# A change to a kernel

A Trainium2 kernel in raw Bass. Each change is traced through the code before it is run; then its result is given, and at the end why.

## The inputs

From the reference program:

~~~python
D_MODEL = 2048
BATCH = 1
SEQ = 128
DEPTH = 1
DEC_BATCH = 1
DEC_SEQ = 256
PAST_LEN = 128
GRID_W = 64
D_MIX = D_MODEL
GLA_WIDTH = D_MIX // 2
GLA_HEADS = 4
GLA_DV = GLA_WIDTH // GLA_HEADS
GLA_DK = GLA_DV // 2
GLA_KDIM = GLA_HEADS * GLA_DK
GLA_RANK = 16
GLA_TAU = 16.0
GLA_CHUNK = 64
HY_WIDTH = D_MIX - GLA_WIDTH
HY_ORDER = 2
HY_SHORT = 3
HY_BANDS = 16
HY_PE_DIM = 1 + 2 * HY_BANDS
HY_FILTER_HIDDEN = 64
HY_TARGET = 1e-2
HY_FAST_PCT = 0.3
HY_SLOW_PCT = 1.5
N_GROUPS = 4
EXP_PER_GROUP = 4
N_EXPERTS = N_GROUPS * EXP_PER_GROUP
TOP_K_IN_GROUP = 2
D_EXPERT = D_MODEL // 4
N_IN_COLS = 2 * GLA_KDIM + 2 * GLA_WIDTH + 2 * GLA_RANK + (HY_ORDER + 1) * HY_WIDTH
EPS = 1e-6
kernel_name = 'hybrid_gla_hyena_hmoe_diffusion_step'
~~~

The reference program's inputs, by name, type and shape:

~~~text
x_prompt: float32 [1, 128, 2048]
x_sample: float32 [1, 256, 2048]
c: float32 [1, 2048]
state_gla_fwd: float32 [1, 1, 4, 128, 256]
state_gla_bwd: float32 [1, 1, 4, 128, 256]
c_ctx: float32 [2048]
w_ada: float32 [1, 2048, 12288]
b_ada: float32 [1, 12288]
g_pre_mix: float32 [1, 2048]
g_post_mix: float32 [1, 2048]
g_pre_ffn: float32 [1, 2048]
g_post_ffn: float32 [1, 2048]
w_in: float32 [1, 2048, 6176]
w_dec_f: float32 [1, 16, 512]
b_dec_f: float32 [1, 512]
w_dec_b: float32 [1, 16, 512]
b_dec_b: float32 [1, 512]
g_gla: float32 [1, 256]
hy_conv_w: float32 [1, 3, 3072]
hy_conv_b: float32 [1, 3072]
hy_w1: float32 [1, 33, 64]
hy_b1: float32 [1, 64]
hy_w2: float32 [1, 64, 64]
hy_b2: float32 [1, 64]
hy_w3: float32 [1, 64, 4096]
hy_freq: float32 [1, 64]
hy_bias: float32 [1, 2, 1024]
g_hy: float32 [1, 1024]
w_out: float32 [1, 2048, 2048]
w_router_grp: float32 [1, 2048, 4]
b_router_grp: float32 [1, 4]
w_router_exp: float32 [1, 2048, 16]
b_router_exp: float32 [1, 16]
w_exp_gate: float32 [1, 16, 2048, 512]
w_exp_up: float32 [1, 16, 2048, 512]
w_exp_down: float32 [1, 16, 512, 2048]
~~~

## The kernel

This version passes the check below. Parts that the changes do not touch are left out, as marked.

~~~python
import math
from contextlib import ExitStack
import numpy as np
import concourse.bass as bass
from concourse import mybir
F32 = mybir.dt.float32
I32 = mybir.dt.int32
ALU = mybir.AluOpType
ACT = mybir.ActivationFunctionType
AX = mybir.AxisListType
P = 128
D = 2048
KT = D // P
SEQ, DEC = 128, 256
NT = (SEQ + DEC) // P
TOK = NT * P
COND = [0, 1, 1]
HEADS, DK, DV, CHUNK = 4, 128, 256, 64
# ... lines 19 to 22 left out
HALF = HYW // 2
# ... lines 24 to 26 left out
NE = NG * EPG
DE = 512
EPS = 1e-6
NCOL = 512
COL_Q, COL_K, COL_V, COL_G = 0, 512, 1024, 2048
COL_LR, COL_HY = 3072, 3104
SLOT = 4096
RING = 3
BLK = 64
MAXB = NE + (2 * TOK - 2) // BLK
# ... lines 37 to 86 left out
        self.e, self.step, self.n, self.last = eng, step_sem, {}, None
    def op(self, ins, sem=None):
        sem = self.step if sem is None else sem
        ins.then_inc(sem, 1)
        self.n[sem.name] = self.n.get(sem.name, 0) + 1
        self.last = (sem, self.n[sem.name])
    def sync(self):
        self.e.wait_ge(*self.last)
ARENA = 26112
MIX = 6144
AT_ARENA = RING * SLOT
AT_HT = AT_ARENA + ARENA
AT_MOD = AT_HT + KT * TOK
AT_GAIN = AT_MOD + 6 * NCOL
# ... lines 101 to 103 left out
def build(nc, T):
    ctx = ExitStack()
    with ctx:
# ... lines 107 to 109 left out
        def S(name):
            if name not in sems:
                sems[name] = ctx.enter_context(nc.semaphore(name))
            return sems[name]
# ... lines 114 to 117 left out
        mod = mem[:, AT_MOD:AT_GAIN].rearrange("p (q n) -> p q n", q=6)
# ... lines 119 to 123 left out
        attm = sb("attm", [P, 2, 2, P])
        sT = sb("sT", [P, KT, 32])
        modT = sb("modT", [P, 2, 2, KT])
        colA = sb("colA", [P, 50])
        colB = sb("colB", [P, 96])
        hdn = sb("hdn", [P, TOK])
        stat = sb("stat", [P, 64])
# ... lines 131 to 148 left out
        ps = ctx.enter_context(nc.psum_tensor("ps", [P, 8, NCOL], F32))
# ... lines 150 to 174 left out
        Pb = [region(MIX + 3072 * d, HEADS, TOK) for d in range(2)]
        Bb = [region(MIX + 1536 + 3072 * d, HEADS, TOK) for d in range(2)]
        ksT = [region(2 * MIX + 1536 * d, NT, HEADS * DK) for d in range(2)]
        vtm = region(2 * MIX + 3072, NT, HEADS * DV)
        gtm = region(3 * MIX, NT, HEADS * DV)
        Sst = region(21504, 2, 6, DV)
        zx = region(0, 3, NT, HALF)
        hyT = region(4608, 4, TOK)
# ... lines 183 to 186 left out
        temps = [fs[:, 0, :], fs[:, 1, :], fs[:, 2, :], region(15104, HALF), region(15616, HALF), region(17920, HALF)]
        odd_rows = [temps[3], ff[:, 1, 1, :]]
# ... lines 189 to 215 left out
        junk = region(25600, DV)
# ... lines 217 to 229 left out
        gate_dram = nc.dram_tensor("gate_rows", [2, D], F32).ap()
        x_rows = [T["x_prompt"][0], T["x_sample"][0, 0:P], T["x_sample"][0, P:2 * P]]
        out_rows = [T["y_prompt"][0], T["y_sample"][0, 0:P], T["y_sample"][0, P:2 * P]]
        uses, used = {}, {b: [] for b in range(8)}
# ... lines 234 to 236 left out
        def wait_read(eng, reader, key):
            eng.wait_ge(S(f"free_{reader}{uses[key][0]}"), nth_read(reader, key))
        def take(pe, bank, key, readers=("dve",)):
            assert key not in uses, key
            if used[bank]:
                for r in uses[used[bank][-1]][1]:
                    wait_read(pe, r, used[bank][-1])
            uses[key] = (bank, readers, len(used[bank]) + 1)
            used[bank].append(key)
        def filled(key):
            return S(f"full{uses[key][0]}")
        def read(eng, key):
            bank, _, nth = uses[key]
            eng.wait_ge(S(f"full{bank}"), nth)
            return bank
        def freed(reader, key):
            return S(f"free_{reader}{uses[key][0]}")
# ... lines 254 to 256 left out
        def next_slot(pe, src):
            i = len(loads)
            slot = i % RING if i < KT else (i - KT + 1) % 2
            nth = 1 + sum(n == slot for n, _ in loads)
            loads.append((slot, src))
            pe.wait_ge(S(f"ring{slot}"), 16 * nth)
            return slot_view(slot).rearrange("p (k n) -> p k n", k=8)
        def slot_done(ins, key=None):
            if key is None:
                n = 1 + sum(s is S("ring_used") for s, _ in released)
                ins.then_inc(S("ring_used"), 1)
                released.append((S("ring_used"), n))
            else:
                ins.then_inc(filled(key), 1)
                released.append((filled(key), uses[key][2]))
        def w_block(w, row0, col0):
            return w[row0:row0 + 8 * P, col0:col0 + NCOL].rearrange("(k p) n -> p k n", p=P)
        w_ada, w_in, w_out = T["w_ada"][0], T["w_in"][0], T["w_out"][0]
        SCAN = [[(0, None, 0), (1, 0, 1), (2, 2, 3), (3, 3, 4), (4, 4, 5)],
                [(1, None, 0), (0, 0, 1), (5, 2, 3), (4, 3, 4), (3, 4, 5)]]
# ... lines 277 to 289 stand in the diff
        def piece_src(n):
            q, a, b = chunk_place(n // PIECES)
            rows = n % PIECES * 4 * P
            cols = q * D + 2 * a * NCOL
            return w_ada[rows:rows + 4 * P, cols:cols + 2 * NCOL].rearrange("(k p) (j c) -> p k j c", p=P, c=NCOL)[
                :, :, :, b * 256:(b + 1) * 256]
# ... lines 296 to 315 stand in the diff
        @block.tensor
        def _(pe):
            mm, tr = nc.tensor.matmul, nc.tensor.transpose
# ... lines 319 to 321 left out
            tr(ps[:, 5, 0:50], rowsA, ident[0:50, 0:50]).then_inc(filled("colA"), 1)
            pe.wait_ge(S("in_rowsB"), 32)
            take(pe, 4, "colB")
            tr(ps[:, 4, 0:96], rowsB, ident[0:96, 0:96]).then_inc(filled("colB"), 1)
            pe.wait_ge(S("in_mlp"), 16 * 9)
            take(pe, 3, "hid1")
# ... lines 328 to 336 stand in the diff
                        r = 32 * (2 * a + j)
# ... lines 338 to 344 stand in the diff
                ada_at[0] += 1
                w = next_slot(pe, w_ada[k * P:(k + 1) * P, third * SLOT:(third + 1) * SLOT])
                for n in range(8):
                    bank, j = ADA_BANK + n // 4, n % 4
# ... lines 349 to 353 left out
                    if k == KT - 1 and n == 3:
                        m.then_inc(filled(key), 1)
                slot_done(m, key if k == KT - 1 else None)
            def x_turn(kt):
# ... lines 358 to 360 left out
                m.then_inc(filled(f"xT{kt}"), 1)
            pe.wait_ge(S("sT_ready"), 2)
            for k in range(KT):
                ada_step()
                if k == KT - 8:
                    pe.wait_ge(S("hid_ready"), 1)
                    take(pe, 3, "hid2")
                    mm(ps[:, 3, 0:TOK], w2s, ftmp[0:HID, 1, :], start=True, stop=True).then_inc(filled("hid2"), 1)
# ... lines 369 to 372 left out
            def mod_columns(q, bank):
# ... lines 374 to 376 left out
                m.then_inc(filled(f"modT{q}"), 1)
            wait_read(pe, "dve", ADA_KEYS[0])
# ... lines 379 to 385 stand in the diff
                    bk = f"{key}_{m_}"
                    if kh == 0:
# ... lines 388 to 390 left out
                    for k in range(8):
# ... lines 392 to 394 left out
                        if kind == "fm":
                            m = mm(ps[:, banks[m_], 0:TOK], v[:, k, m_ * P:(m_ + 1) * P], hT[:, kk, :],
                                   start=(kk == 0), stop=(kk == KT - 1))
# ... lines 398 to 406 stand in the diff
                for kh in range(2):
                    project_half(key, kind, w, col0, kh, readers, None, banks)
# ... lines 409 to 415 left out
            m.then_inc(filled("lr"), 1)
            wait_read(pe, "act", "lr")
            pe.wait_ge(S("in_dec"), 128)
            for d in range(2):
                for h in range(HEADS):
                    take(pe, 4 + h % 2, f"la{d}{h}", ("act", "dve"))
                    mm(ps[:, 4 + h % 2, 0:TOK], wdec[:, d, h * DK:(h + 1) * DK], lrT,
                       start=True, stop=True).then_inc(filled(f"la{d}{h}"), 1)
# ... lines 424 to 426 left out
            for d in range(2):
                pe.wait_ge(S("ks_ready"), d + 1)
                for t in range(NT):
                    take(pe, 4 + t % 2, f"ks{d}{t}", ("act",))
                    for h in range(HEADS):
# ... lines 432 to 438 stand in the diff
                for i in range(5):
# ... lines 440 to 487 stand in the diff
            def filter_taps(ho):
# ... lines 489 to 491 left out
                for t in range(NT):
                    for d in range(2):
                        half, key = slice(HID * d, HID * (d + 1)), f"f{ho}{t}{d}"
                        take(pe, (7, 4, 5, 6, 7, 4)[2 * t + d], key)
                        mm(ps[:, uses[key][0], :], hdn[half, t * P:(t + 1) * P], w3[half, :], start=True,
                           stop=True).then_inc(filled(key), 1)
            def filter_norms(ho):
                pe.wait_ge(S("absf_ready"), NT * (ho + 1))
                for s, tiles in enumerate(TILES):
# ... lines 501 to 503 left out
                    m.then_inc(filled(f"norm{ho}{s}"), 1)
            def filter_spectrum(ho):
                if ho == 0:
                    pe.wait_ge(S("in_dft"), 16)
                for t, table, row, bank in ((0, COS, 0, 4), (0, SIN, 1, 7), (1, COS, 2, 5), (2, COS_ODD, 3, 6),
                                            (1, SIN, 4, 0), (2, SIN_ODD, 5, 1)):
                    pe.wait_ge(S("fsd_ready"), 2 * NT * ho + 2 * t + 1 + table % 2)
                    transform(fs[:, t, :] if table % 2 == 0 else ff[:, t, 0, :], table, f"G{ho}{row}", bank,
                              ("act",) if t == 2 else ("dve",))
            def conv_ahead(ho):
                if ho % 2:
                    wait_read(pe, "dve", f"c{ho - 1}2")
                else:
                    wait_read(pe, "act", f"zx{ho // 2}0{NT - 1}")
# ... lines 518 to 520 left out
            def conv_back(ho):
                for t in range(NT):
                    pe.wait_ge(S("Y_ready"), 6 * ho + 2 * t + 2)
                    take(pe, 4 + t, f"c{ho}{t}")
                    for i in range(2):
# ... lines 526 to 546 stand in the diff
                for kt in range(8):
                    bank = banks[kt % 2]
# ... lines 549 to 554 left out
                    m.then_inc(filled(f"yT{g}{kt}"), 1)
# ... lines 556 to 560 left out
            out_half(0, 0)
# ... lines 562 to 568 stand in the diff
            for nb in (2, 3):
                if nb == 3:
# ... lines 571 to 574 left out
            for t in range(NT):
                pe.wait_ge(S("x2_scaled"), t + 1)
                for g in range(4):
                    key, bank = f"h2T{t}{g}", (0, 1, 2, 4)[g]
# ... lines 579 to 582 left out
                    m.then_inc(filled(key), 1)
# ... lines 584 to 591 left out
            m.then_inc(filled("routerT"), 1)
            def turn_back(t):
                for g in range(4):
                    key, bank = f"h2{t}{g}", (0, 1, 2, 4)[g]
# ... lines 596 to 888 left out
        def _(act):
# ... lines 890 to 912 left out
            def roots(col, n, width):
                a.sync()
                s = stat[:, col:col + n]
                a.op(A(s, s, ACT.Sqrt, bias=stat[:, 62:63], scale=1.0 / width), S("rms"))
# ... lines 917 to 928 left out
            def copy_out(key, dst, func=ACT.Copy):
                b = read(act, key)
                n = dst.shape[-1]
                a.op(A(dst, ps[:, b, 0:n], func), freed("act", key))
# ... lines 933 to 953 left out
            for i in range(2):
                for t in range(NT):
                    copy_out(f"v{i}_{t}", vtm[:, t, i * NCOL:(i + 1) * NCOL])
# ... lines 957 to 1001 stand in the diff
                    b = read(act, key)
# ... lines 1003 to 1010 left out
            def h_columns2(t):
                for g in (0, 2):
                    b = read(act, f"h2T{t}{g}")
                    for i in range(4):
                        kt = 4 * g + i
                        a.op(A(hT[:, kt, t * P:(t + 1) * P], ps[:, b, i * P:(i + 1) * P], ACT.Identity,
                               bias=modT[:, 0, COND[t], kt:kt + 1], scale=modT[:, 1, COND[t], kt:kt + 1]),
# ... lines 1018 to 1026 left out
            for nb in range(4):
                for t in range(NT):
# ... lines 1029 to 1034 left out
                    a.op(A(h_tm[:, t, nb * NCOL:(nb + 1) * NCOL], ps[:, b, :], ACT.Square,
                           accum_out=stat[:, c:c + 1]), freed("act", key))
# ... lines 1037 to 1087 left out
        def _(dve):
# ... lines 1089 to 1091 left out
            def inverse_roots(col, n):
                rms_n[0] += 1
                dve.wait_ge(S("rms"), rms_n[0])
                v.op(ve.reciprocal(stat[:, col:col + n], stat[:, col:col + n]))
                v.sync()
# ... lines 1097 to 1101 left out
            def sine_argument(key, bcol, n_rows):
# ... lines 1103 to 1114 left out
                v.op(ve.scalar_tensor_tensor(out=u, in0=n, scalar=-TWO_PI_LO, in1=u, op0=ALU.mult, op1=ALU.add))
                v.sync()
# ... lines 1117 to 1132 stand in the diff
                    return
                v.sync()
                g = gain[:, {1: 0, 2: 1, 4: 2, 5: 3}[q], :]
                if q % 3 == 1:
                    v.op(ve.scalar_tensor_tensor(out=mod[:, q, :], in0=mod[:, q, :], scalar=1.0, in1=g, op0=ALU.add,
# ... lines 1138 to 1166 stand in the diff
            sine_argument("hid2", 1, P)
            mod_row(0)
# ... lines 1169 to 1178 left out
            for kt in range(KT):
                for c, toks in ((0, slice(0, SEQ)), (1, slice(SEQ, TOK))):
# ... lines 1181 to 1187 stand in the diff
                    wait_read(dve, "act", f"la{d}{h}")
                    v.op(ve.tensor_scalar(Pb[d][:, h, :], ps[:, b, 0:TOK], colA[:, 42 + 4 * d + h:43 + 4 * d + h], 0.0,
# ... lines 1190 to 1193 left out
            for d in range(2):
# ... lines 1195 to 1197 left out
                for h in range(HEADS):
                    s = slice(None, None, (1, -1)[d])
                    v.op(ve.tensor_tensor_scan(Bb[d][:, h, s], reset[:, :], Pb[d][:, h, s], 0.0, ALU.mult, ALU.add))
# ... lines 1201 to 1207 stand in the diff
                dve.wait_ge(S("decay_exp"), 3 * (d + 1))
                v.op(ve.tensor_copy(decs[:, d, :, :].rearrange("p h c -> p (h c)"), chunks(Pb[d])[:, :, LAST[d]]))
                v.sync()
                v.op(ve.scalar_tensor_tensor(out=Pb[d], in0=qf, scalar=DK ** -0.5, in1=Pb[d], op0=ALU.mult,
# ... lines 1212 to 1222 stand in the diff
                        dve.wait_ge(S("state_out"), 32 * h)
                    if i == 2:
                        dve.wait_ge(S("in_s0"), 32 * (h + 1))
                    for d in range(2):
                        c, old, new = SCAN[d][i]
                        key = f"upd{h}{i}{d}"
                        upd, sem = ps[:, read(dve, key), 0:DV], freed("dve", key)
                        if old is None:
                            v.op(ve.tensor_copy(Sst[:, d, new, :], upd), sem)
                        else:
                            v.op(ve.scalar_tensor_tensor(out=Sst[:, d, new, :], in0=Sst[:, d, old, :],
# ... lines 1234 to 1239 stand in the diff
                    v.op(ve.copy_predicated(attm[:, t % 2, d, :], masks[:, d, :], ps[:, b, d * P:(d + 1) * P]),
                         freed("dve", f"att{h}{t}") if d == 1 else None)
            def gate_output(h, t):
# ... lines 1243 to 1259 stand in the diff
                    u, y = ps[:, b, 0:TOK], hyT[:, m_, :]
                    uw = u[:, SEQ:TOK].rearrange("p (r s) -> p r s", s=CHUNK)
                    yw = y[:, SEQ:TOK].rearrange("p (r s) -> p r s", s=CHUNK)
                    for tap, w in ((0, colB[:, c:c + 1]), (2, colB[:, 48 + c:49 + c])):
                        to = lambda n: slice(1, n) if tap == 0 else slice(0, n - 1)
                        fr = lambda n: slice(0, n - 1) if tap == 0 else slice(1, n)
                        v.op(ve.scalar_tensor_tensor(out=y[:, to(SEQ)], in0=u[:, fr(SEQ)], scalar=w, in1=y[:, to(SEQ)],
                                                     op0=ALU.mult, op1=ALU.add))
                        v.op(ve.scalar_tensor_tensor(out=yw[:, :, to(CHUNK)], in0=uw[:, :, fr(CHUNK)], scalar=w,
                                                     in1=yw[:, :, to(CHUNK)], op0=ALU.mult, op1=ALU.add),
                             freed("dve", key) if tap == 2 else None)
                        if tap == 0:
                            v.sync()
            def filter_sums(ho, meanwhile):
                dve.wait_ge(S("in_decay"), 16 * (ho // 2 + 1))
                for t in range(NT):
                    for d in range(2):
                        key = f"f{ho}{t}{d}"
                        b = read(dve, key)
                        v.op(ve.tensor_tensor(ff[:, t, d, :], ps[:, b, :], decay[:, t, :], ALU.mult), freed("dve", key))
                v.sync()
                dve.sem_inc(S("taps_read"), 1)
                for t in range(NT):
                    dve.wait_ge(S("abs_done"), 2 * (NT * ho + t + 1))
                    v.op(ve.tensor_tensor(fs[:, t, :], fs[:, t, :], Gs[:, t, :], ALU.add), S("absf_ready"))
                v.op(ve.memset(ff[0:1, 0:2, 1, :], 0.0))
                v.sync()
                meanwhile()
                dve.wait_ge(filled(f"norm{ho}1"), uses[f"norm{ho}1"][2])
                for t in range(NT):
                    v.op(ve.tensor_tensor(fs[:, t, :], ff[:, t, 0, :], ff[:, t, 1, :], ALU.add), S("fsd_ready"))
                    v.op(ve.tensor_tensor(ff[:, t, 0, :], ff[:, t, 0, :], ff[:, t, 1, :], ALU.subtract), S("fsd_ready"))
                for s in range(2):
                    b = read(dve, f"norm{ho}{s}")
                    v.op(ve.reciprocal(temps[4 + s], ps[:, b, :]), freed("dve", f"norm{ho}{s}"))
            def filter_spectrum(ho):
                dve.wait_ge(S("in_bias"), 16 * (ho + 1))
                for row in range(2):
                    b = read(dve, f"G{ho}{row}")
                    v.op(ve.tensor_tensor(Gs[:, row, :], ps[:, b, :], temps[4], ALU.mult), freed("dve", f"G{ho}{row}"))
                for i in range(2):
                    e = read(dve, f"G{ho}{2 + 2 * i}")
                    wait_read(dve, "act", f"G{ho}{3 + 2 * i}")
                    v.op(ve.tensor_tensor(Gs[:, 2 + i, :], ps[:, e, :], odd_rows[i], ALU.add))
                    v.op(ve.tensor_tensor(Gs[:, 4 + i, :], ps[:, e, :], odd_rows[i], ALU.subtract),
                         freed("dve", f"G{ho}{2 + 2 * i}"))
                    v.sync()
                    for row in (2 + i, 4 + i):
                        v.op(ve.tensor_tensor(Gs[:, row, :], Gs[:, row, :], temps[5], ALU.mult))
                v.sync()
                for row in (0, 2, 4):
                    v.op(ve.tensor_tensor(Gs[:, row, :], Gs[:, row, :], biasr, ALU.add), S("G_done") if row == 4 else None)
                v.sync()
# ... lines 1313 to 1318 left out
            def long_conv(ho):
# ... lines 1320 to 1324 left out
                for i in range(2):
                    e = read(dve, f"Z{ho}{2 + 2 * i}")
                    wait_read(dve, "act", f"Z{ho}{3 + 2 * i}")
# ... lines 1328 to 1343 left out
            def gate_conv(ho):
                if ho == 1:
                    dve.wait_ge(S("state_out"), 32 * HEADS)
                for t in range(NT):
# ... lines 1348 to 1390 stand in the diff
                    b = read(dve, f"h2T{t}{g}")
# ... lines 1392 to 1396 left out
            def norm_tile(t):
# ... lines 1398 to 1407 left out
                inverse_roots(28 + t, 1)
# ... lines 1409 to 1422 stand in the diff
                for t in range(NT):
# ... lines 1424 to 1554 left out
def kernel(**inputs):
# ... lines 1556 to 1560 left out
    T = {name: nc.dram_tensor("in_" + name, a.shape, mybir.dt.from_np(a.dtype), kind="ExternalInput").ap()
         for name, a in arrays.items()}
    for name, shape in _OUTS:
        T[name] = nc.dram_tensor("out_" + name, shape, F32, kind="ExternalOutput").ap()
# ... lines 1565 to 1567 left out
~~~

## The check

Each version is built for the chip and then run in the instruction-level simulator with its race detector on. The run must end, and the outputs must be finite and agree with the reference within bounds. A version can fail by a data race, a semaphore race, a deadlock, NaN or inf, wrong values, a read of memory that it has not written, or a refusal by the build. The simulator fills memory that was never written with NaN and refuses most reads of bytes that still belong to an earlier tile.

## Change 1, to the kernel above

~~~diff
--- before.py
+++ after.py
@@ -277,13 +277,12 @@
         STATE_IN = [{1: 0, 2: 2, 3: 3, 4: 4, 5: 5}, {0: 0, 5: 2, 4: 3, 3: 4, 2: 5}]
         ADA_BANK = 6
         ADA_KEYS = ["ada0", "ada1", "ada2", "ada3", "ada4", "ada5"]
-        EARLY = 10
         CHUNKS, PIECES = 16, 4
         ADA_SUMS = {("q", 1): 0, ("k", 1): 1, ("v1", 0): 2, ("v1", 1): 3, ("g0", 0): 4, ("g0", 1): 5, ("g1", 0): 6,
-                    ("g1", 1): 7, ("hy00", 0): 8, ("hy00", 1): 9, ("hy01", 1): 10, ("hy02", 0): 11, ("hy10", 0): 12,
-                    ("wo1", 0): 13, ("wo1", 1): 14, ("wo2", 0): 15}
-        PIECES_AFTER = {1: 4, 2: 2, 4: 4, 5: 1, 6: 4, 7: 3, 8: 4, 9: 4, 10: 3, 11: 4, 12: 3, 13: 4, 14: 2, 15: 4,
-                        16: 2, 17: 2, 18: 2, 19: 1, 20: 1, 22: 1, 24: 1, 25: 1, 26: 1, 27: 3, 28: 3}
+                    ("hy00", 0): 7, ("hy01", 0): 8, ("hy01", 1): 9, ("hy11", 0): 10, ("hy12", 0): 11,
+                    ("wo0", 1): 12, ("wo1", 1): 13, ("wo2", 0): 14, ("wo3", 0): 15}
+        PIECES_AFTER = {1: 4, 2: 2, 4: 4, 5: 1, 6: 4, 7: 3, 8: 4, 9: 4, 10: 3, 11: 1, 12: 2, 13: 3, 14: 2, 15: 3,
+                        16: 3, 17: 3, 18: 1, 20: 1, 22: 1, 24: 1, 25: 2, 27: 2, 28: 4, 29: 4, 30: 2}
         assert sum(PIECES_AFTER.values()) == CHUNKS * PIECES
         def chunk_place(m):
             return 2 + m // 4, m // 2 % 2, m % 2
@@ -296,20 +295,13 @@
         def piece_view(n):
             at_ = 2 * SLOT + n % 2 * (SLOT // 2)
             return mem[:, at_:at_ + SLOT // 2].rearrange("p (k n) -> p k n", k=4)
-        SUMS_AT = [AT_MOD if m % 2 == 0 or m in (1, 13) else AT_ARENA + {11: 3072, 15: MIX}.get(m, 0)
-                   for m in range(CHUNKS)]
+        SUMS_AT = [{3: AT_ARENA, 5: AT_ARENA, 7: AT_ARENA, 8: AT_ARENA + 3072, 10: AT_ARENA + 22016,
+                    13: AT_ARENA + MIX, 15: AT_ARENA + MIX}.get(m, AT_MOD) for m in range(CHUNKS)]
         def chunk_sums(m):
             at_ = SUMS_AT[m]
             return mem[:, at_:at_ + 2 * NCOL].rearrange("p (c n) -> p c n", c=2)
-        def wait_chunk_summed(eng, m):
-            if m in CLOSING:
-                bank, _, nth = uses[chunk_key(m)]
-                eng.wait_ge(S(f"full{bank}"), nth)
-            else:
-                eng.wait_ge(S("chunk_summed"), m + 1 - sum(c < m for c in CLOSING))
-        CLOSING = [3, 7] + list(range(EARLY, CHUNKS))
         def chunk_key(m):
-            return ADA_KEYS[2 + m // 4] + (f"chunk{m}" if m > EARLY else "")
+            return f"chunk{m}"
         HYENA_BLOCKS = [(0, 0, None), (0, 1, None), (0, 2, 0), (1, 1, 1), (1, 0, 2), (1, 2, 3)]
         TURNED = {c: f"zx{hb}{part}{NT - 1}" for hb, part, c in HYENA_BLOCKS if c is not None}
         block = ctx.enter_context(nc.Block())
@@ -328,9 +320,8 @@
             mm(ps[0:HID, 3, 0:TOK], w1s, pe_sb, start=True, stop=True).then_inc(filled("hid1"), 1)
             def ada_sum(m):
                 q, a, b = chunk_place(m)
-                key, bank = chunk_key(m), ADA_BANK + q % 2
-                if m % 4 == 0 or m > EARLY:
-                    take(pe, bank, key)
+                key, bank = chunk_key(m), 7
+                take(pe, bank, key)
                 pe.wait_ge(S("chunk_ready"), m + 1)
                 for c in range(2):
                     for j in range(2):
@@ -338,7 +329,7 @@
                         mi = mm(ps[r:r + 32, bank, b * 256:(b + 1) * 256], one_col[:, c, :],
                                 chunk_sums(m)[:, c, j * 256:(j + 1) * 256], start=(c == 0), stop=(c == 1),
                                 skip_group_check=True)
-                mi.then_inc(filled(key) if m in CLOSING else S("chunk_summed"), 1)
+                mi.then_inc(filled(key), 1)
             ada_at = [0]
             def ada_step():
                 third, k = divmod(ada_at[0], KT)
@@ -379,7 +370,8 @@
             mod_columns(0, 2)
             pe.wait_ge(S("mod_ready"), 1)
             mod_columns(1, 3)
-            def project_half(key, kind, w, col0, kh, readers=("act",), between=None, banks=(0, 1, 2, 3)):
+            def project_half(key, kind, w, col0, kh, readers=("act",), between=None, banks=(0, 1, 2, 3),
+                             head=iter(()), turn=iter(())):
                 n = 4 if kind == "fm" else NT
                 v = next_slot(pe, w_block(w, kh * 8 * P, col0))
                 for m_ in range(n):
@@ -398,9 +390,16 @@
                         else:
                             m = mm(ps[:, banks[m_], :], hT[:, kk, m_ * P:(m_ + 1) * P], v[:, k, :],
                                    start=(kk == 0), stop=(kk == KT - 1))
-                    if kh == 1 and m_ < n - 1:
-                        m.then_inc(filled(bk), 1)
-                slot_done(m, bk if kh == 1 else None)
+                        if k == 7 and (m_ < n - 1 or kh == 0):
+                            if kh == 1:
+                                m.then_inc(filled(bk), 1)
+                            if m_ == n - 1:
+                                slot_done(m)
+                        elif k == 7:
+                            slot_done(m, bk)
+                        if (m_ * 8 + k + 1) % n == 0:
+                            next(head, None)
+                    next(turn, None)
                 if (key, kh) in ADA_SUMS:
                     ada_sum(ADA_SUMS[key, kh])
             def project(key, kind, w, col0, readers=("act",), banks=(0, 1, 2, 3)):
@@ -432,7 +431,6 @@
                         m = tr(ps[:, 4 + t % 2, h * DK:(h + 1) * DK], Tb[d][:, h, t * P:(t + 1) * P], ident)
                     m.then_inc(filled(f"ks{d}{t}"), 1)
             project("g0", "tm", w_in, COL_G)
-            project("g1", "tm", w_in, COL_G + NCOL)
             def gla_updates(h):
                 wait_read(pe, "act", "ks12")
                 wait_read(pe, "act", "v1_2")
@@ -440,48 +438,55 @@
                     for d in range(2):
                         c = SCAN[d][i][0]
                         r = CHUNK * (c % 2)
-                        take(pe, 4 - d, f"upd{h}{i}{d}")
-                        m = mm(ps[:, 4 - d, 0:DV], ksT[d][r:r + CHUNK, c // 2, h * DK:(h + 1) * DK],
+                        take(pe, 4 + d, f"upd{h}{i}{d}")
+                        m = mm(ps[:, 4 + d, 0:DV], ksT[d][r:r + CHUNK, c // 2, h * DK:(h + 1) * DK],
                                vtm[r:r + CHUNK, c // 2, h * DV:(h + 1) * DV], start=True, stop=True)
                         m.then_inc(filled(f"upd{h}{i}{d}"), 1)
+                    if i < 4:
+                        yield
             def gla_scores(h, t):
-                take(pe, 5, f"att{h}{t}")
+                take(pe, 6, f"att{h}{t}")
                 for d in range(2):
-                    m = mm(ps[:, 5, d * P:(d + 1) * P], Bb[d][:, h, t * P:(t + 1) * P],
+                    m = mm(ps[:, 6, d * P:(d + 1) * P], Bb[d][:, h, t * P:(t + 1) * P],
                            Pb[d][:, h, t * P:(t + 1) * P], start=True, stop=True)
                 m.then_inc(filled(f"att{h}{t}"), 1)
             def gla_output(h, t):
-                take(pe, t, f"o{h}{t}", ("act", "dve"))
+                o = 4 + t % 2
+                take(pe, o, f"o{h}{t}", ("act", "dve"))
                 wait_read(pe, "dve", f"att{h}{t}")
                 if t == 0:
                     wait_read(pe, "dve", f"upd{h}41")
                     pe.wait_ge(S("in_s0"), 32 * (h + 1))
                 for d in range(2):
-                    mm(ps[:, t, 0:DV], attm[:, t % 2, d, :], vtm[:, t, h * DV:(h + 1) * DV], start=(d == 0),
+                    mm(ps[:, o, 0:DV], attm[:, t % 2, d, :], vtm[:, t, h * DV:(h + 1) * DV], start=(d == 0),
                        stop=False, skip_group_check=True)
                 inter = [(d, c) for d in range(2) for c in (2 * t, 2 * t + 1) if c in STATE_IN[d]]
                 for d, c in inter:
                     r = CHUNK * (c % 2)
-                    m = mm(ps[r:r + CHUNK, t, 0:DV], Pb[d][:, h, c * CHUNK:(c + 1) * CHUNK],
+                    m = mm(ps[r:r + CHUNK, o, 0:DV], Pb[d][:, h, c * CHUNK:(c + 1) * CHUNK],
                            Sst[:, d, STATE_IN[d][c], :], start=False, stop=(d, c) == inter[-1],
                            skip_group_check=True)
                 m.then_inc(filled(f"o{h}{t}"), 1)
             def gla_head(h):
-                gla_updates(h)
+                yield from gla_updates(h)
                 gla_scores(h, 0)
+                yield
                 for t in range(NT):
                     if t + 1 < NT:
                         gla_scores(h, t + 1)
                     gla_output(h, t)
-            def hy_turn(hb, part):
-                wait_read(pe, "dve", f"hy{hb}{part}_3")
+                    yield
+            def hy_turn(hb, part, banks=(2, 3, 2)):
                 for t in range(NT):
-                    key, bank = f"zx{hb}{part}{t}", (2, 3, 2)[t]
+                    if t == 0:
+                        wait_read(pe, "dve", f"hy{hb}{part}_3")
+                    key, bank = f"zx{hb}{part}{t}", banks[t]
                     toks = slice(0, SEQ) if t == 0 else slice(SEQ + t - 1, TOK, 2)
                     take(pe, bank, key, ("act",))
                     for m_ in range(4):
                         m = tr(ps[:, bank, m_ * P:(m_ + 1) * P], hyT[:, m_, toks], ident)
                     m.then_inc(filled(key), 1)
+                    yield
             def transform(src, table, key, bank, readers):
                 take(pe, bank, key, readers)
                 mm(ps[:, bank, :], dft[:, table, :], src, start=True, stop=True).then_inc(filled(key), 1)
@@ -526,21 +531,32 @@
                         m = mm(ps[:, 4 + t, :], dft[:, BACK + 2 * t + i, :], Yb[:, 2 * t + i, :], start=(i == 0),
                                stop=(i == 1))
                     m.then_inc(filled(f"c{ho}{t}"), 1)
+            project_half("g1", "tm", w_in, COL_G + NCOL, 0)
+            project_half("g1", "tm", w_in, COL_G + NCOL, 1, head=gla_head(0))
             for hb, part, ho in HYENA_BLOCKS:
                 where = (f"hy{hb}{part}", "fm", w_in, COL_HY + part * HYW + hb * HALF)
-                project_half(*where, 0, readers=("act", "dve"))
-                if ho is None:
-                    project_half(*where, 1, readers=("act", "dve"))
-                    gla_head(2 * part)
-                    gla_head(2 * part + 1)
-                    hy_turn(hb, part)
+                both = ("act", "dve")
+                if (hb, part) == (0, 0):
+                    project_half(*where, 0, both, head=gla_head(1))
+                    project_half(*where, 1, both, head=gla_head(2))
                     continue
+                if (hb, part) == (0, 1):
+                    head = gla_head(3)
+                    next(head)
+                    project_half(*where, 0, both, head=head, turn=hy_turn(0, 0, (7, 7, 7)))
+                    project_half(*where, 1, both)
+                    continue
+                if ho == 0:
+                    project_half(*where, 0, both, turn=hy_turn(0, 1, (7, 7, 7)))
+                else:
+                    project_half(*where, 0, both)
                 if ho > 0:
                     conv_back(ho - 1)
                 filter_taps(ho)
                 project_half(*where, 1, readers=("act", "dve"), between=lambda: filter_norms(ho))
                 filter_spectrum(ho)
-                hy_turn(hb, part)
+                for _ in hy_turn(hb, part):
+                    pass
                 conv_ahead(ho)
             def turn_y(g, banks):
                 pe.wait_ge(*((S("ygla_ready"), NT * HEADS), (S("yhy_ready"), NT))[g])
@@ -562,7 +578,7 @@
             conv_back(3)
             out_half(1, 0)
             turn_y(1, (6, 7))
-            wait_read(pe, "dve", ADA_KEYS[3])
+            wait_read(pe, "dve", chunk_key(7))
             mod_columns(3, 6)
             out_half(0, 1)
             out_half(1, 1)
@@ -957,45 +973,67 @@
             for d in range(2):
                 for t in range(NT):
                     copy_out(f"ks{d}{t}", ksT[d][:, t, :])
-            for i in range(2):
-                for t in range(NT):
-                    copy_out(f"g{i}_{t}", gtm[:, t, i * NCOL:(i + 1) * NCOL], ACT.Silu)
-            def head_squares(h):
-                for t in range(NT):
-                    b = read(act, f"o{h}{t}")
-                    wait_read(act, "dve", f"o{h}{t}")
-                    a.sync()
-                    c = 8 + t * HEADS + h
-                    a.op(A(junk, ps[:, b, 0:DV], ACT.Square, accum_out=stat[:, c:c + 1]), freed("act", f"o{h}{t}"))
+            def gate_rows(i, t):
+                copy_out(f"g{i}_{t}", gtm[:, t, i * NCOL:(i + 1) * NCOL], ACT.Silu)
+            def head_squares(h, t):
+                b = read(act, f"o{h}{t}")
+                wait_read(act, "dve", f"o{h}{t}")
+                a.sync()
+                c = 8 + t * HEADS + h
+                a.op(A(junk, ps[:, b, 0:DV], ACT.Square, accum_out=stat[:, c:c + 1]), freed("act", f"o{h}{t}"))
+            def conv_middle(hb, part, m_):
+                key, c = f"hy{hb}{part}_{m_}", part * 8 + hb * 4 + m_
+                b = read(act, key)
+                a.op(A(hyT[:, m_, :], ps[:, b, 0:TOK], ACT.Identity, bias=colB[:, 72 + c:73 + c],
+                       scale=colB[:, 24 + c:25 + c]), freed("act", key))
+            def rows_out(hb, part, t):
+                copy_out(f"zx{hb}{part}{t}", zx[:, part, t, :])
+            for t in range(NT):
+                gate_rows(0, t)
             act.wait_ge(S("ks_ready"), 2)
-            for hb, part, ho in HYENA_BLOCKS:
+            gate_rows(1, 0)
+            gate_rows(1, 1)
+            head_squares(0, 0)
+            head_squares(0, 1)
+            gate_rows(1, 2)
+            head_squares(0, 2)
+            for t in range(NT):
+                head_squares(1, t)
+            for m_ in range(3):
+                conv_middle(0, 0, m_)
+            head_squares(2, 0)
+            head_squares(2, 1)
+            conv_middle(0, 0, 3)
+            head_squares(2, 2)
+            rows_out(0, 0, 0)
+            rows_out(0, 0, 1)
+            head_squares(3, 0)
+            head_squares(3, 1)
+            rows_out(0, 0, 2)
+            head_squares(3, 2)
+            roots(8, NT * HEADS, DV)
+            for m_ in range(4):
+                conv_middle(0, 1, m_)
+            for t in range(NT):
+                rows_out(0, 1, t)
+            for hb, part, ho in HYENA_BLOCKS[2:]:
                 if ho is not None:
                     for t in range(NT):
                         for d in range(2):
                             wait_read(act, "dve", f"f{ho}{t}{d}")
                             a.op(A((fs, Gs)[d][:, t, :], ff[:, t, d, :], ACT.Abs), S("abs_done"))
                 for m_ in range(4):
-                    key, c = f"hy{hb}{part}_{m_}", part * 8 + hb * 4 + m_
-                    b = read(act, key)
-                    a.op(A(hyT[:, m_, :], ps[:, b, 0:TOK], ACT.Identity, bias=colB[:, 72 + c:73 + c],
-                           scale=colB[:, 24 + c:25 + c]), freed("act", key))
-                if ho is None:
-                    head_squares(2 * part)
-                    head_squares(2 * part + 1)
-                    if part == 1:
-                        roots(8, NT * HEADS, DV)
-                else:
-                    for i in range(2):
-                        copy_out(f"G{ho}{3 + 2 * i}", odd_rows[i])
+                    conv_middle(hb, part, m_)
+                for i in range(2):
+                    copy_out(f"G{ho}{3 + 2 * i}", odd_rows[i])
                 if hb == 1:
                     wait_read(act, "dve", f"c{ho - 1}2")
                 for t in range(NT):
-                    copy_out(f"zx{hb}{part}{t}", zx[:, part, t, :])
-                if ho is not None:
-                    for i in range(2):
-                        if i == 0:
-                            act.wait_ge(S("G_done"), ho + 1)
-                        copy_out(f"Z{ho}{3 + 2 * i}", temps[2 + i])
+                    rows_out(hb, part, t)
+                for i in range(2):
+                    if i == 0:
+                        act.wait_ge(S("G_done"), ho + 1)
+                    copy_out(f"Z{ho}{3 + 2 * i}", temps[2 + i])
             def y_columns(g):
                 for kt in range(8):
                     key = f"yT{g}{kt}"
@@ -1117,16 +1155,17 @@
                 v.op(ve.tensor_scalar(u, u, PI_SAFE, -PI_SAFE, ALU.min, ALU.max), S("sin_arg"))
             dve.wait_ge(S("in_mlp"), 16 * 9)
             sine_argument("hid1", 0, HID)
-            def mod_chunks(key, chunks_):
-                b = read(dve, key)
-                for m in chunks_:
-                    q, a, h = chunk_place(m)
-                    r, cols = slice(64 * a, 64 * a + 64), slice(256 * h, 256 * h + 256)
-                    v.op(ve.tensor_tensor(mod[r, q, cols], mod[r, q, cols], ps[r, b, cols], ALU.add),
-                         freed("dve", key) if m == chunks_[-1] else None)
+            def mod_chunk(m):
+                if m == 0:
+                    dve.wait_ge(S("in_rows"), 16 * 10)
+                b = read(dve, chunk_key(m))
+                q, a, h = chunk_place(m)
+                r, cols = slice(64 * a, 64 * a + 64), slice(256 * h, 256 * h + 256)
+                v.op(ve.tensor_tensor(mod[r, q, cols], mod[r, q, cols], ps[r, b, cols], ALU.add),
+                     freed("dve", chunk_key(m)))
             def mod_row(q):
                 dve.wait_ge(S("in_rows"), 16 * 10)
-                if q < 4:
+                if q < 2:
                     b = read(dve, ADA_KEYS[q])
                     v.op(ve.tensor_tensor(mod[:, q, :], mod[:, q, :], ps[:, b, :], ALU.add), freed("dve", ADA_KEYS[q]))
                 if q % 3 == 0:
@@ -1138,29 +1177,34 @@
                                                  op1=ALU.mult), S("mod_ready"))
                 else:
                     v.op(ve.tensor_tensor(mod[:, q, :], mod[:, q, :], g, ALU.mult), S("mod_ready"))
-            def ada_pieces(m, which):
-                before = [i for i in range(m) if SUMS_AT[i] == SUMS_AT[m]]
-                if before and which[0] == 0:
-                    wait_chunk_summed(dve, before[-1])
-                for i in which:
-                    n = PIECES * m + i
-                    dve.wait_ge(S(f"piece{n % 2}"), 32 * (n // 2 + 1))
-                    for k in range(4):
-                        for c in range(2):
-                            w, scale, o = piece_view(n)[:, k, :], sT[:, 4 * i + k, c:c + 1], chunk_sums(m)[:, c, :]
-                            if i + k == 0:
-                                v.op(ve.tensor_scalar(o, w, scale, None, ALU.mult))
-                            else:
-                                if c == 0:
-                                    v.sync()
-                                last = (k == 3 and c == 1)
-                                v.op(ve.scalar_tensor_tensor(out=o, in0=w, scalar=scale, in1=o, op0=ALU.mult, op1=ALU.add),
-                                     S("piece_used") if last else None)
-                v.sync()
-                if which[-1] == PIECES - 1:
-                    dve.sem_inc(S("chunk_ready"), 1)
-            def ada_chunk(m):
-                ada_pieces(m, range(PIECES))
+            def ada_steps():
+                for m in range(CHUNKS):
+                    before = [i for i in range(m) if SUMS_AT[i] == SUMS_AT[m]]
+                    if before:
+                        bank, _, nth = uses[chunk_key(before[-1])]
+                        dve.wait_ge(S(f"full{bank}"), nth)
+                    for i in range(PIECES):
+                        n = PIECES * m + i
+                        dve.wait_ge(S(f"piece{n % 2}"), 32 * (n // 2 + 1))
+                        for k in range(4):
+                            for c in range(2):
+                                w, scale, o = piece_view(n)[:, k, :], sT[:, 4 * i + k, c:c + 1], chunk_sums(m)[:, c, :]
+                                if i + k == 0:
+                                    v.op(ve.tensor_scalar(o, w, scale, None, ALU.mult))
+                                else:
+                                    if c == 0:
+                                        v.sync()
+                                    last = (k == 3 and c == 1)
+                                    v.op(ve.scalar_tensor_tensor(out=o, in0=w, scalar=scale, in1=o, op0=ALU.mult,
+                                                                 op1=ALU.add), S("piece_used") if last else None)
+                            if i == PIECES - 1 and k == 3:
+                                v.sync()
+                                dve.sem_inc(S("chunk_ready"), 1)
+                            yield
+            ada = ada_steps()
+            def run(n):
+                for _ in range(n):
+                    next(ada)
             inverse_roots(0, NT)
             for t in range(NT):
                 v.op(ve.tensor_scalar(h_tm[:, t, :], x_sb[:, t, :], stat[:, t:t + 1], None, ALU.mult), S("x_scaled"))
@@ -1181,7 +1225,7 @@
                     v.op(ve.tensor_scalar(hT[:, kt, toks], hT[:, kt, toks], modT[:, 1, c, kt:kt + 1],
                                           modT[:, 0, c, kt:kt + 1], ALU.mult, ALU.add),
                          S("h_modulated") if c == 1 else None)
-            ada_chunk(0)
+            run(16)
             for d in range(2):
                 for h in range(HEADS):
                     b = read(dve, f"la{d}{h}")
@@ -1201,7 +1245,7 @@
                 v.sync()
                 last = chunks(Bb[d])[:, :, LAST[d]:LAST[d] + 1].to_broadcast([P, HEADS * NCH, CHUNK])
                 v.op(ve.tensor_tensor(chunks(Tb[d]), last, chunks(Bb[d]), ALU.subtract), S("decay_sums"))
-            ada_chunk(1)
+            run(16)
             wait_read(dve, "act", "q_3")
             wait_read(dve, "act", "k_3")
             for d in range(2):
@@ -1212,11 +1256,12 @@
                                              op1=ALU.mult))
                 v.op(ve.tensor_tensor(Bb[d], kf, Bb[d], ALU.mult))
                 v.op(ve.tensor_tensor(Tb[d], kf, Tb[d], ALU.mult), S("ks_ready"))
-            for m in range(2, 10):
-                ada_chunk(m)
+            mod_chunk(0)
+            for m in range(2, 7):
+                run(16)
+                mod_chunk(m - 1)
                 if m == 5:
                     mod_row(2)
-            mod_row(3)
             def state_updates(h):
                 for i in range(5):
                     if i == 1 and h > 0:
@@ -1234,6 +1279,8 @@
                                                          scalar=decs[:, d, h, c:c + 1], in1=upd, op0=ALU.mult,
                                                          op1=ALU.add), sem)
                     v.sync()
+                    if i < 4:
+                        meanwhile(h, i)
             def mask_scores(h, t):
                 b = read(dve, f"att{h}{t}")
                 for d in range(2):
@@ -1243,17 +1290,24 @@
                 b = read(dve, f"o{h}{t}")
                 o = gtm[:, t, h * DV:(h + 1) * DV]
                 v.op(ve.tensor_tensor(o, ps[:, b, 0:DV], o, ALU.mult), freed("dve", f"o{h}{t}"))
+            def meanwhile(h, event):
+                if h == 2:
+                    run(1)
+                    if event % 2 == 1:
+                        short_conv(0, 0, event // 2)
+                else:
+                    run((2, 1, 2, 1, 1, 1, 2, 2)[event])
             def gla_head(h):
                 state_updates(h)
                 mask_scores(h, 0)
+                meanwhile(h, 4)
                 for t in range(NT):
                     if t + 1 < NT:
                         mask_scores(h, t + 1)
                     gate_output(h, t)
-            dve.wait_ge(S("in_masks"), 16)
-            wait_read(dve, "act", "g1_2")
-            def short_conv(hb, part):
-                for m_ in range(4):
+                    meanwhile(h, 5 + t)
+            def short_conv(hb, part, m_):
+                if True:
                     key, c = f"hy{hb}{part}_{m_}", part * 8 + hb * 4 + m_
                     b = read(dve, key)
                     wait_read(dve, "act", key)
@@ -1348,43 +1402,47 @@
                     b = read(dve, f"c{ho}{t}")
                     dst = zx[:, 0, t, :] if ho % 2 == 0 else z2[:, t, ho // 2, :]
                     v.op(ve.tensor_tensor(dst, ps[:, b, :], zx[:, 1 + ho % 2, t, :], ALU.mult), freed("dve", f"c{ho}{t}"))
-            for hb, part, ho in HYENA_BLOCKS:
-                if ho is not None:
-                    if ho > 0:
-                        long_conv(ho - 1)
-                        gate_conv(ho - 1)
-                    else:
-                        ada_pieces(11, (2, 3))
-                        ada_pieces(12, (0, 1))
-                        mod_chunks(chunk_key(11), [11])
-                    if ho == 2:
-                        mod_chunks(chunk_key(12), [12])
-                    filter_sums(ho, lambda: ada_pieces(*((12, (2,)), (12, (3,)), (13, (0,)), (13, (1,)))[ho]))
-                elif part == 1:
-                    ada_chunk(10)
-                    ada_pieces(11, (0, 1))
-                short_conv(hb, part)
-                if ho is None and part == 1:
-                    mod_chunks(ADA_KEYS[4], [8, 9, 10])
-                if ho is None:
-                    gla_head(2 * part)
-                    gla_head(2 * part + 1)
-                    if part == 1:
-                        inverse_roots(8, NT * HEADS)
-                        for t in range(NT):
-                            for h in range(HEADS):
-                                o, c = gtm[:, t, h * DV:(h + 1) * DV], 8 + t * HEADS + h
-                                v.op(ve.tensor_scalar(o, o, stat[:, c:c + 1], None, ALU.mult), S("ygla_ready"))
-                else:
-                    filter_spectrum(ho)
+            dve.wait_ge(S("in_masks"), 16)
+            wait_read(dve, "act", "g0_2")
+            mod_chunk(6)
+            gla_head(0)
+            gla_head(1)
+            mod_chunk(7)
+            wait_read(dve, "act", "g1_2")
+            gla_head(2)
+            gla_head(3)
+            mod_chunk(8)
+            run(3)
+            short_conv(0, 1, 0)
+            run(2)
+            short_conv(0, 1, 1)
+            inverse_roots(8, NT * HEADS)
+            for t in range(NT):
+                for h in range(HEADS):
+                    o, c = gtm[:, t, h * DV:(h + 1) * DV], 8 + t * HEADS + h
+                    v.op(ve.tensor_scalar(o, o, stat[:, c:c + 1], None, ALU.mult), S("ygla_ready"))
+            short_conv(0, 1, 2)
+            run(3)
+            short_conv(0, 1, 3)
+            mod_chunk(9)
+            run(15)
+            for hb, part, ho in HYENA_BLOCKS[2:]:
+                if ho > 0:
+                    long_conv(ho - 1)
+                    if ho in (1, 3):
+                        mod_chunk({1: 10, 3: 11}[ho])
+                    gate_conv(ho - 1)
+                filter_sums(ho, lambda: run(4))
+                for m_ in range(4):
+                    short_conv(hb, part, m_)
+                filter_spectrum(ho)
             long_conv(3)
-            ada_pieces(13, (2, 3))
+            run(8)
             gate_conv(3)
             inverse_roots(20, NT)
             for t in range(NT):
                 z = z2[:, t, :, :].rearrange("p a b -> p (a b)")
                 v.op(ve.tensor_scalar(z, z, stat[:, 20 + t:21 + t], None, ALU.mult), S("yhy_ready"))
-            mod_chunks(chunk_key(13), [13])
             mod_columns(3, 0)
             def h_columns2(t):
                 for g in (1, 3):
@@ -1409,14 +1467,20 @@
                 v.op(ve.tensor_scalar(h_tm[:, t, :], x_sb[:, t, :], stat[:, 28 + t:29 + t], None, ALU.mult),
                      S("x2_scaled"))
             mod_row(4)
-            ada_chunk(14)
+            run(11)
             dve.wait_ge(S("in_gate"), 16 * NT)
             for nb in range(4):
+                if nb == 1:
+                    mod_chunk(12)
+                    run(14)
                 if nb == 2:
-                    mod_chunks(chunk_key(14), [14])
-                    ada_chunk(15)
+                    mod_chunk(13)
+                    run(15)
+                    mod_chunk(14)
                 if nb == 3:
-                    mod_chunks(chunk_key(15), [15])
+                    for _ in ada:
+                        pass
+                    mod_chunk(15)
                     mod_columns(4, 1)
                     mod_row(5)
                 js = slice(nb * NCOL, (nb + 1) * NCOL)
~~~

### Trace

1. Hunks in order.
- Constants: `EARLY` and `CLOSING` go; `ADA_SUMS`, `PIECES_AFTER` and `SUMS_AT` are rewritten; `chunk_key(m)` becomes `chunk{m}`.
- PE `ada_sum`: every chunk takes bank 7 and increments `filled(key)`.
- `project_half`: new `head`/`turn` generators, advanced inside the k loop and per `m_`.
- PE GLA: updates move to banks 4/5, scores to 6, outputs to 4/5; `gla_updates` and `gla_head` yield. `hy_turn` may use bank 7.
- The PE schedule interleaves heads 0..3 with g1, hy00 and hy01.
- ACT: the same work is re-ordered one tile at a time.
- DVE: `mod_chunk(m)` replaces `mod_chunks`; `ada_steps()` is one generator advanced by `run(n)`; `meanwhile` spreads steps through the heads; the Hyena loop and tail are re-timed.

2. `PIECES_AFTER`. The running sum is 4, 6, 10, 11, 15, 18, 22, 26, 29, 30, 32, 35, 37, 40, 43, 46, 47, 48, 49, 50, 52, 54, 58, 62, 64. `CHUNKS * PIECES` is 64, so the assert holds. The issuing DMA code is left out.

3. Do the PE generators finish? `gla_head` yields 4 times in `gla_updates`, once after the first scores and 3 times in the t loop: 8. A "tm" half has 24 matmuls and `% 3` gives 8 calls; an "fm" half has 32 and `% 4` gives 8. The eighth call runs `gla_output(h, 2)`. Head 3 has one extra `next(head)`. `hy_turn` yields 3 times against 4 `next(turn)` calls. Nothing is left unissued.

4. Banks 4, 5 and 6 in the heads. `take` waits for the readers of the bank's previous key, so output t=2 in bank 4 waits for ACT and DVE to have read `o{h}0`. ACT issues `head_squares(0, 0)` and `(0, 1)` before `gate_rows(1, 2)`, and neither needs g1_2. DVE waits for `g1_2` only before head 2, whose gates are columns 512 and up; heads 0 and 1 use the g0 columns. The order is consistent on the three engines.

5. Overlays in `SUMS_AT`. Chunk 7 sits at arena 0, where `zx` part 0 goes. `rows_out(0,0,0)` reads a key that PE fills after `ada_sum(7)`, and the Trainium skill's TensorE page has matmuls complete in program order, so PE's reads of the sums are over. Chunk 8 at 3072 lies under `zx` part 2, first written in block (0,2). Chunk 10 at 22016 covers `Sst[:, 0, 2..5]`; its first write is step 161, issued after DVE read the `full` of `o32`, PE's last state read. Could the state output DMA still be reading there? The guard `dve.wait_ge(S("state_out"), 32 * h)` stands at i=1, where d=0 writes slot 1, outside the overlay, which suggests slot 1 is what leaves; the DMA itself is left out.

6. Now the chunk producer. `ada_steps` yields once per k: 4 pieces by 4 k gives 16 steps per chunk, and `dve.sem_inc(S("chunk_ready"), 1)` runs at `i == PIECES - 1 and k == 3`, that is in the 16th step. So `chunk_ready` reaches m+1 only at step 16(m+1). Since `ada_sum(m)` waits for m+1, each `mod_chunk(m)` must follow step 16(m+1) in DVE order.

7. Steps by hand. `run(16)` for chunks 0 and 1, then five times for m=2..6: 112. `mod_chunk(1..5)` trail inside this loop; `mod_chunk(6)` needs 112 and has it, with `ada_sum(6)` at ("g1", 0) ahead of head 0. Heads 0, 1 and 3 run 2+1+2+1+1+1+2+2 = 12 each; head 2 runs 1 at each of 8 events, 8.
- After heads 0 and 1: 136. `mod_chunk(7)` needs 128.
- After heads 2 and 3: 156. `mod_chunk(8)` needs 144; PE's wait in hy01 half 0 is met at the end of head 2, 144 exactly.
- `run(3)`, `run(2)`, `run(3)`: 164. `mod_chunk(9)` needs 160.
- `run(15)`: 179.
- ho=0: `filter_sums(0, lambda: run(4))` gives 183.
- ho=1: `mod_chunk(10)` needs 176; then 187.
- ho=2: 191.
- ho=3: `mod_chunk(11)` comes after `long_conv(2)` and before `filter_sums(3)`. It needs 192 and the count is 191.

8. Is the shortfall real? The 191st step is m=11, i=3, k=2; the increment is in k=3. Nothing unseen can add a step: `run` and `ada` are new names, so every call to them is an added line, and all added lines are printed. `meanwhile` is called at i=0..3, then 4, then 5..7: 8 events, not 9. The total agrees too: 191+4+8+11+14+15 = 243, leaving 13 for `for _ in ada`, which makes 256 = 16·16. The arithmetic is sound.

9. Following it. ("hy12", 0) maps to 11, so after the first half of block (1, 2, 3) PE runs `pe.wait_ge(S("chunk_ready"), 12)`, while the semaphore stands at 11. DVE runs `mod_chunk(11)`, whose `read(dve, chunk_key(11))` waits for `full7` at this key's ordinal. Could another bank-7 fill satisfy that? Ordinals count takes in PE order; later fills such as `filter_taps(3)` come after `ada_sum(11)` in PE's stream, and earlier ones are counted below it. Only PE's blocked `ada_sum(11)` brings the count there. DVE's step 192 is in `filter_sums(3)`, behind that wait. Neither engine can proceed.

10. Remaining places. `mod_chunk(12)` would have 214 of 208, `mod_chunk(13)` 228 of 224, `mod_chunk(14)` 243 of 240, and `mod_chunk(15)` the full 256. Only chunk 11 is short. The early `wait_chunk_summed` is replaced by a `full` wait on the preceding chunk with the same address, which PE's in-order completion supports.

11. Weighing. The overlays and bank rotation are closed by `take`/`read` waits or PE order, as far as the printed lines show. The one-step shortfall at `mod_chunk(11)` is independent of timing: PE waits for `chunk_ready` 12, DVE waits for PE's chunk 11 fill. The forecast is a deadlock in block ho=3, on every schedule.

Verdict before the run: it deadlocks (chance of passing: 4 in 100).

### Result

The version deadlocked.

~~~text
DeadlockException: Deadlock detected!
simulate(): machine quiescent with 37 timeline(s) still parked — deadlock:
  core 0 I-1688: parked on SemWait { wait: SyncWait { sync_type: semaphore, id: 127, ant_name: Some("chunk_ready"), wait_mode: sem_ge_imm, wait_value: Some(12), wait_reg: None }, receive_overhead_ns: 29 }
  core 0 I-4383: parked on SemWait { wait: SyncWait { sync_type: semaphore, id: 180, ant_name: Some("piece_used"), wait_mode: sem_ge_imm, wait_value: Some(48), wait_reg: None }, receive_overhead_ns: 0 }
  core 0 I-4999: parked on SemWait { wait: SyncWait { sync_type: semaphore, id: 121, ant_name: Some("free_dve6"), wait_mode: sem_ge_imm, wait_value: Some(25), wait_reg: None }, receive_overhead_ns: 8 }
  core 0 I-5445: parked on SemWait { wait: SyncWait { sync_type: semaphore, id: 126, ant_name: Some("free_dve7"), wait_mode: sem_ge_imm, wait_value: Some(23), wait_reg: None }, receive_overhead_ns: 8 }
[cut]
~~~

## Trying a fix

Steps 7 to 9 found it: `chunk_ready` 12 in I-1688 is `ada_sum(11)`, lacking step 192. `piece_used` 48 in I-4383 lacks that same step. The count before `mod_chunk(11)` must rise by one; `run(15)` after `mod_chunk(9)` can supply it from a piece already awaited.

~~~diff
--- before.py
+++ after.py
@@ -1426,5 +1426,5 @@
             short_conv(0, 1, 3)
             mod_chunk(9)
-            run(15)
+            run(16)
             for hb, part, ho in HYENA_BLOCKS[2:]:
                 if ho > 0:
~~~

The counts become 180, 184, 188 and 192, so chunk 11 is complete before `mod_chunk(11)`, and chunk 12 still starts after it. The tail reaches 196, 204, 215, 229 and 244, and `for _ in ada` takes the last 12. Step 229 now needs piece 57 earlier, likely issued in the group of piece 56. The larger risk is a fault hidden behind the deadlock, in left-out tail lines. Chance of passing: 82 in 100.

The patched version passed the check.

The run confirms the repaired count and shows no second fault; the patched version was not run on a chip. It cures the fault: the producer completes chunk 11 before the read. The split into steps stays; one step moves ahead of the Hyena loop, and step 192 moves from `filter_sums(3)` to `filter_sums(2)`. A `run(1)` just before `mod_chunk(11)` would also supply it. That piece 57 goes out with piece 56 guesses at left-out lines.

## Why change 1 failed

The rule, from the code: a chunk's producing steps must precede, on the DVE's one queue, the read that waits for its sum. Before the change, `ada_pieces(11, (2, 3))` stood ahead of `mod_chunks(chunk_key(11), [11])` and finished the chunk. A chip would hang as well (not run): the Trainium skill's page on debugging hangs lists unsatisfiable semaphore waits as a cause.

The trace in hindsight. The forecast of a deadlock was right. Step 7 decided it: "It needs 192 and the count is 191". Steps 8 and 9 closed the ways out and hold. Step 5 left the state output DMA open because its lines are left out. The patched version keeps that placement and passed the check with its race detector on. Step 11 speaks of the overlays in general, though step 5 worked only chunks 7, 8 and 10.

To carry over. When a producer is cut into small steps spread through one engine's stream, add up the steps before each read on that engine that waits, through another engine, for the finished unit; a total that comes right at the end does not show it.
